# A change to a kernel

A Trainium2 kernel in raw Bass. Each change is traced through the code before it is run; then its result is given, and at the end why.

## The inputs

From the reference program:

~~~python
D_MODEL = 1024
BATCH = 1
SEQ = 512
DEPTH = 1
CONV_WIDTH = 512
CONV_KERNEL = 31
N_HEADS = 8
QK_NOPE_DIM = 64
QK_ROPE_DIM = 32
V_HEAD_DIM = 64
Q_LORA_RANK = 384
KV_LORA_RANK = 256
ROPE_THETA = 10000.0
Q_BLOCK = 128
QK_HEAD_DIM = QK_NOPE_DIM + QK_ROPE_DIM
MLA_WIDTH = N_HEADS * V_HEAD_DIM
D_FF = 2816
FFN_KERNEL = 3
N_BRANCHES = 2
NORM_EPS = 1e-6
IN_SPLITS = (2 * CONV_WIDTH, Q_LORA_RANK, KV_LORA_RANK, QK_ROPE_DIM, N_BRANCHES * D_MODEL)
D_IN = 2 * CONV_WIDTH + Q_LORA_RANK + KV_LORA_RANK + QK_ROPE_DIM + N_BRANCHES * D_MODEL
ATT_HEADS = 8
ATT_HEAD_DIM = 128
KV_LATENT = 256
IDX_HEADS = 8
IDX_DIM = 64
TOPK_MAX = 256
ATT_SCALE = ATT_HEAD_DIM ** -0.5
INDEX_SCALE = (IDX_HEADS ** -0.5) * (IDX_DIM ** -0.5)
DN_HEADS = 8
DN_DK = 128
DN_DV = 128
CONV_WIDTH_2 = 4
CHUNK = 64
N_GROUPS = 4
EXPERTS_PER_GROUP = 8
N_EXPERTS = N_GROUPS * EXPERTS_PER_GROUP
EXPERT_TOPK = 2
EXPERT_FF = 512
MOE_BLOCK = 128
LN_EPS = 1e-5
RMS_EPS = 1e-6
N_IN = sum(COL_SIZES)
def setup_inputs(seed=0):
    out = dict(first_inputs(seed))
    for name, value in second_inputs(seed + 1).items():
        if name != "x":
            out[name + "_2"] = value
    return out
def setup_inputs(seed=0):
    import zlib
    import numpy as np
    out = dict(_drawn_inputs(seed))
    spreads = {}
    factors = {'norm1_g': 4.662,
     'conv_dw_b': 3.056,
     'conv_ln_g': 4.217,
     'conv_ln_b': 4.872,
     'b_conv_out': 3.364,
     'q_norm_g': 8.0,
     'kv_norm_g': 8.0,
     'norm2_g': 3.224,
     'ffn_dw_b': 3.06,
     'b_ada_2': 3.941,
     'kv_norm_g_2': 8.0,
     'dn_norm_g_2': 26.552}
    for name, (base, spread) in spreads.items():
        noise = np.random.default_rng([zlib.crc32(name.encode()), seed]).standard_normal(out[name].shape)
        drawn = base * np.exp(spread * noise) if base else spread * noise
        out[name] = jnp.asarray(drawn.astype(out[name].dtype))
    for name, factor in factors.items():
        out[name] = (out[name] * factor).astype(out[name].dtype)
    return out
~~~

## The kernel

This version passes the check below. Parts that the changes do not touch are left out, as marked.

~~~python
from contextlib import ExitStack
import numpy as np
import concourse.bass as bass
from concourse import mybir
ACT = mybir.ActivationFunctionType
ALU = mybir.AluOpType
AX = mybir.AxisListType
F32 = mybir.dt.float32
I32 = mybir.dt.int32
U32 = mybir.dt.uint32
P = 128
S = 512
TT = S // P
D = 1024
DT = D // P
CW, CK = 512, 31
CT = CW // P
HPAD = CK // 2
H1, NOPE, ROPE, VD = 8, 64, 32, 64
QR, KVR = 384, 256
FF = 2816
FT = FF // P
RING = 4
CHUNK = 32
# ... lines 25 to 30 stand in the diff
        self.jobs = []
        self.number = {}
        self.emptied = {}
        self.count = {"act": 0, "dve": 0}
        self.first = {}
        self.last_user = {}
    def weights(self, blocks):
# ... lines 38 to 43 left out
    def job(self, name, i, engine, blocks=None, shared=None):
        n = len(self.jobs)
        self.jobs.append((name, i, engine))
        self.number[name, i] = n
        self.count[engine] += 1
        self.emptied[name, i] = (engine, self.count[engine])
        if blocks is not None:
            at, many = self.weights(blocks), len(blocks)
        elif shared is not None:
            at, many = shared
        else:
            return
        self.first[name, i] = at
        for c in range(at // CHUNK, (at + many - 1) // CHUNK + 1):
            self.last_user[c] = n
def column_blocks(weight, rows, cols):
    return [(weight, k, cols) for k in range(rows // P)]
def span(a, n=P):
    return ("cols", a, n)
# ... lines 63 to 69 left out
def plan_first(p):
    kr = 2 * CW + QR + KVR
    g0 = kr + ROPE
    p.job("ss1", 0, "act")
    for t in range(CT):
        p.job("cgate", t, "act", column_blocks("w_in", D, span(CW + t * P)))
        p.job("cval", t, "dve", column_blocks("w_in", D, span(t * P)))
    for t in range(QR // P):
        p.job("qc", t, "act", column_blocks("w_in", D, span(2 * CW + t * P)))
    for t in range(KVR // P):
        p.job("kvc", t, "act", column_blocks("w_in", D, span(2 * CW + QR + t * P)))
    p.job("ssq", 0, "act")
    p.job("kr", 0, "dve", column_blocks("w_in", D, ("rope", None, kr)))
    p.job("sskv", 0, "act")
    for h in range(H1):
        base = h * (NOPE + ROPE)
        p.job("uq", h, "dve", column_blocks("w_uq", QR, ("rope", base, base + NOPE)))
    for i in range(H1 // 2):
        p.job("uk", i, "act", column_blocks("w_ukv", KVR, ("pair", 2 * i * P, (2 * i + 1) * P)))
# ... lines 89 to 92 left out
    n = H1 * TT
    for i in range(n + 2):
        if i < n:
            p.job("sc", i, "act")
        if 1 <= i <= n:
            p.job("pt", i - 1, "act" if i % 2 else "dve")
        if i >= 2:
# ... lines 100 to 113 stand in the diff
    for t in range(FT):
        p.job("fg", t, "dve", column_blocks("w_ffn_up", D, span(t * P)))
        p.job("fu", t, "dve", column_blocks("w_ffn_up", D, span(FF + t * P)))
    for t in range(DT):
        p.job("fd", t, "dve", column_blocks("w_ffn_down", FF, span(t * P)))
    p.job("ssf", 0, "act")
def block_array(inputs, block):
# ... lines 121 to 168 left out
def vec_layout():
    at = 0
    for name, n in (("norm1_g", 8), ("conv_dw_w", CT * CK), ("conv_dw_b", CT), ("conv_ln_g", CT),
                    ("conv_ln_b", CT), ("b_conv_out", 8), ("q_norm_g", 3), ("kv_norm_g", 2),
# ... lines 173 to 180 left out
def vec_array(inputs):
# ... lines 182 to 187 left out
    for name, n in (("norm1_g", 8), ("conv_dw_b", CT), ("conv_ln_g", CT), ("conv_ln_b", CT),
                    ("b_conv_out", 8), ("q_norm_g", 3), ("kv_norm_g", 2), ("norm2_g", 8),
# ... lines 190 to 192 left out
    put("conv_dw_w", inputs["conv_dw_w"][0].reshape(CK, CT, P).transpose(2, 1, 0).reshape(P, -1))
# ... lines 194 to 205 left out
class Core:
    def __init__(self, nc, ctx, plan, args):
# ... lines 208 to 213 left out
        self.ones = self.sb("ones", [P, P])
        self.vecs = self.sb("vecs", [P, NVEC])
        self.cons = self.sb("cons", [P, 4 + DT])
        self.arena = self.sb("arena", [P, ARENA])
# ... lines 218 to 221 left out
        rows = nc.dram_tensor("expert_rows", [NB * SLOTS, D], F32, kind="Internal").ap()
# ... lines 223 to 231 left out
    def sem(self, name):
        if name not in self.sems:
            self.sems[name] = self.ctx.enter_context(self.nc.semaphore(name))
        return self.sems[name]
    def vec(self, name, i=0):
        at = VECS[name][0] + i
        return self.vecs[:, at:at + 1]
    def view(self, at, *shape):
        n = int(np.prod(shape))
        assert at + n <= ARENA, (at, n)
        v = self.arena[:, at:at + n]
        if len(shape) == 2:
            return v.rearrange("p (a b) -> p a b", a=shape[0])
        if len(shape) == 3:
            return v.rearrange("p (a b c) -> p a b c", a=shape[0], b=shape[1])
        return v
    def bank(self, name, i):
        return self.ps[:, self.plan.number[name, i] % BANKS, :]
    def reused(self, name, i):
        return self.plan.number[name, i] >= BANKS
    def bank_free(self, name, i):
        return self.put_away(*self.plan.jobs[self.plan.number[name, i] - BANKS][:2])
    def finished(self, name, i):
        return self.sem("job_done"), self.plan.number[name, i] + 1
    def put_away(self, name, i):
        who, value = self.plan.emptied[name, i]
        return self.sem("emptied_" + who), value
# ... lines 259 to 264 left out
    def emptied(self, who, name, i):
        self.given[who] += 1
        assert self.plan.emptied[name, i] == (who, self.given[who]), (name, i, who)
        return self.sem("emptied_" + who)
ARENA = 34936 + 64
X_, H_, BIG_ = 0, 4096, 8192
U_ = BIG_ + FT * S
CV_ = U_ + CT * (S + CK - 1)
C_ = CV_ + CT * S
SQ_ = C_ + 3072
RS_ = SQ_ + 4 * S
TAB_ = RS_ + S
TMP_ = TAB_ + S
# ... lines 278 to 283 stand in the diff
            sp.wait_ge(c.sem("job_done"), c.plan.last_user[n - RING] + 1)
        sp.dma_start(c.ring[:, n % RING, :], c.args["stream"][n]).then_inc(c.sem(f"weights{n % RING}"), 16)
def first_pe(c, pe):
    x, h = c.view(X_, DT, S), c.view(H_, DT, S)
    qn, kvn = c.view(C_, 3, S), c.view(C_ + 3 * S, 2, S)
    qT, kT, v = c.view(BIG_, H1, S), c.view(BIG_ + 4096, H1, S), c.view(BIG_ + 8192, TT, S)
    sq = c.view(SQ_, 4, S)
    prob, probT = c.view(TMP_, 2, S), c.view(TMP_ + 2 * S, 2, TT, P)
    o, oT = c.view(O_, TT, S), c.view(C_, TT, S)
    cv, mg, act = c.view(CV_, CT, S), c.view(BIG_, DT, S), c.view(BIG_, FT, S)
    sq_used = c.sem("squares_used")
    squares = [0, 0]
    def gemm(name, i, rhs, tiles, ready=None, since=0):
        if c.reused(name, i):
            pe.wait_ge(*c.bank_free(name, i))
        bank, at = c.bank(name, i), c.plan.first[name, i]
        for k in range(tiles):
            if k == 0 or (at + k) % CHUNK == 0:
                pe.wait_ge(*c.landed(at + k))
            if ready:
                pe.wait_ge(c.sem(ready), since + k + 1)
            m = pe.matmul(bank, c.weight(at + k), rhs(k), start=k == 0, stop=k == tiles - 1)
        m.then_inc(c.sem("job_done"), 1)
    def column_sum(name, k, tiles):
        if k == 0 and c.reused(name, 0):
            pe.wait_ge(*c.bank_free(name, 0))
        squares[0] += 1
        pe.wait_ge(c.sem("squares"), squares[0])
        m = pe.matmul(c.bank(name, 0), c.ones[:, :], sq[:, k % 4, :], start=k == 0, stop=k == tiles - 1)
        m.then_inc(c.sem("job_done") if k == tiles - 1 else sq_used, 1)
    def column_sums(name, tiles):
        for k in range(tiles):
            column_sum(name, k, tiles)
    pe.wait_ge(c.sem("constants"), 2)
    column_sums("ss1", DT)
    for t in range(CT):
        if t == 0:
            gemm("cgate", t, lambda k: c.view(HG_, DT, S)[:, k, :], DT, ready="h1")
        else:
            gemm("cgate", t, lambda k: h[:, k, :], DT)
        gemm("cval", t, lambda k: h[:, k, :], DT, ready=None if t else "h1", since=DT)
    for t in range(3):
        gemm("qc", t, lambda k: h[:, k, :], DT)
    for t in range(2):
        gemm("kvc", t, lambda k: h[:, k, :], DT)
    column_sums("ssq", 3)
    gemm("kr", 0, lambda k: h[:, k, :], DT)
    column_sums("sskv", 2)
    for i in range(H1):
        gemm("uq", i, lambda k: qn[:, k, :], 3, ready=None if i else "qn")
    pe.wait_ge(c.sem("kvn"), 2)
    for i in range(H1 // 2):
        gemm("uk", i, lambda k: kvn[:, k, :], 2)
    for t in range(TT):
        pe.wait_ge(*c.bank_free("v", t))
        bank = c.bank("v", t)
# ... lines 340 to 343 left out
        m.then_inc(c.sem("job_done"), 1)
    n = H1 * TT
    pe.wait_ge(c.sem("kr_spread"), H1)
    pe.wait_ge(*c.put_away("v", TT - 1))
    for i in range(n + 2):
        if i < n:
            hd, t = i // TT, i % TT
            pe.wait_ge(*c.bank_free("sc", i))
# ... lines 352 to 354 left out
            pe.matmul(bank, qT[0:96, hd, t * P:(t + 1) * P], kT[0:96, hd, :], start=True, stop=True) \
                .then_inc(c.sem("job_done"), 1)
        if 1 <= i <= n:
            pe.wait_ge(*c.bank_free("pt", i - 1))
# ... lines 359 to 362 left out
            m.then_inc(c.sem("job_done"), 1)
        if i >= 2:
            j = i - 2
            hd = j // TT
            pe.wait_ge(*c.bank_free("pv", j))
            bank = c.bank("pv", j)
            pe.wait_ge(*c.put_away("pt", j))
            for k in range(TT):
                m = pe.matmul(bank[:, 0:VD], probT[:, j % 2, k, :], v[:, k, hd * VD:(hd + 1) * VD],
                              start=k == 0, stop=k == TT - 1)
            m.then_inc(c.sem("job_done"), 1)
    for t in range(TT):
        pe.wait_ge(*c.bank_free("ot", t))
        bank = c.bank("ot", t)
        pe.wait_ge(*c.put_away("pv", n - TT + t))
# ... lines 378 to 398 stand in the diff
            column_sum("ss2", t - 2, DT)
    for k in (DT - 2, DT - 1):
        column_sum("ss2", k, DT)
    for t in range(FT):
        gemm("fg", t, lambda k: h[:, k, :], DT, ready=None if t else "h2")
        gemm("fu", t, lambda k: h[:, k, :], DT, ready=None if t else "h2", since=DT)
    pe.wait_ge(c.sem("act"), FT)
    for t in range(DT):
        gemm("fd", t, lambda k: act[:, k, :], FT)
# ... lines 408 to 411 left out
def first_act(c, a):
    x, h = c.view(X_, DT, S), c.view(H_, DT, S)
    qc, kvc, kr = c.view(C_, 3, S), c.view(C_ + 3 * S, 2, S), c.view(C_ + 5 * S, S)
    qT, kT, v = c.view(BIG_, H1, S), c.view(BIG_ + 4096, H1, S), c.view(BIG_ + 8192, TT, S)
    sq, tmp, rstd = c.view(SQ_, 4, S), c.view(TMP_, 6, S), c.view(RS_, S)
    prob, probT = c.view(TMP_, 2, S), c.view(TMP_ + 2 * S, 2, S)
    o, oT, cv = c.view(O_, TT, S), c.view(C_, TT, S), c.view(CV_, CT, S)
# ... lines 419 to 421 left out
    def squares(source, tiles, before=lambda k: None, tables=False):
        for k in range(tiles):
            if tables and k == tiles - 1:
                a.activation(nmax[:, 3:4], eps, ACT.Sqrt)
            before(k)
            if k >= 4:
                used[0] += 1
                a.wait_ge(c.sem("squares_used"), used[0])
            a.activation(sq[:, k % 4, :], source(k), ACT.Square).then_inc(c.sem("squares"), 1)
        used[0] += tiles - 1 - max(tiles - 4, 0)
    def root(name, width, out=None):
        a.wait_ge(*c.finished(name, 0))
        bank = c.bank(name, 0)
        a.activation(rstd if out is None else out, bank, ACT.Sqrt, bias=eps, scale=1.0 / width) \
            .then_inc(c.emptied("act", name, 0), 1)
# ... lines 437 to 440 left out
    squares(lambda k: x[:, k, :], DT)
    a.wait_ge(c.sem("angle"), 1)
    a.activation(c.view(TAB_, S)[64:P], c.view(TAB_, S)[64:P], ACT.Sin).then_inc(c.sem("table"), 1)
    root("ss1", D)
    for t in range(CT):
# ... lines 446 to 448 left out
        bank = c.bank("cgate", t)
        if t >= 2:
            a.wait_ge(*c.put_away("cval", t - 2))
        a.activation(tmp[:, t % 2, :], bank, ACT.Sigmoid).then_inc(c.emptied("act", "cgate", t), 1)
    for t in range(3):
        a.wait_ge(*c.finished("qc", t))
        bank = c.bank("qc", t)
        a.activation(sq[:, t, :], bank, ACT.Square).then_inc(c.sem("squares"), 1)
        a.activation(qc[:, t, :], bank, ACT.Copy).then_inc(c.emptied("act", "qc", t), 1)
    used[0] += 2
    a.wait_ge(c.sem("h1"), 2 * DT)
    for t in range(2):
        a.wait_ge(*c.finished("kvc", t))
        bank = c.bank("kvc", t)
        a.activation(kvc[:, t, :], bank, ACT.Copy).then_inc(c.emptied("act", "kvc", t), 1)
    root("ssq", QR)
    a.drain()
    for t in range(2):
        a.activation(sq[:, t, :], kvc[:, t, :], ACT.Square).then_inc(c.sem("squares"), 1)
    used[0] += 1
    root("sskv", KVR, c.view(TMP_ + 2 * S, S))
    for i in range(H1):
        a.wait_ge(*c.finished("uq", i))
        bank = c.bank("uq", i)
        a.activation(qT[0:NOPE, i, :], bank[0:NOPE], ACT.Copy, scale=(NOPE + ROPE) ** -0.5) \
            .then_inc(c.sem("q_plain"), 1)
    for i in range(H1 // 2):
        a.wait_ge(*c.finished("uk", i))
        bank = c.bank("uk", i)
        a.activation(kT[0:NOPE, 2 * i, :], bank[0:64], ACT.Copy)
        a.activation(kT[0:NOPE, 2 * i + 1, :], bank[64:P], ACT.Copy).then_inc(c.emptied("act", "uk", i), 1)
    for t in range(TT):
        a.wait_ge(*c.finished("v", t))
        bank = c.bank("v", t)
        a.activation(v[:, t, :], bank, ACT.Copy).then_inc(c.emptied("act", "v", t), 1)
    for rows in (c.xs_blocks, c.y_blocks[NE - LAST:NB]):
        a.dma_start(rows, c.args["zeros"].to_broadcast([rows.shape[0], SLOTS, D])).then_inc(c.sem("zeroed"), 16)
    n = H1 * TT
    a.wait_ge(c.sem("kvn"), 2)
    for i in range(n + 1):
        if i < n:
# ... lines 490 to 494 left out
            a.activation(prob[:, i % 2, :], bank, ACT.Exp, bias=nmax[:, i % 4:i % 4 + 1],
                         accum_out=rsum[:, i % 4:i % 4 + 1]).then_inc(c.emptied("act", "sc", i), 1)
        if i >= 1 and i % 2:
            j = i - 1
            a.wait_ge(*c.finished("pt", j))
            bank = c.bank("pt", j)
            if j >= 2:
                a.wait_ge(*c.finished("pv", j - 2))
            a.activation(probT[:, j % 2, :], bank, ACT.Copy).then_inc(c.emptied("act", "pt", j), 1)
    for t in range(TT):
        a.wait_ge(*c.finished("ot", t))
# ... lines 506 to 535 stand in the diff
    root("ss2", D)
    for t in range(FT):
        for j, name in enumerate(("fg", "fu")):
            f = t + j * FT
            a.wait_ge(*c.finished(name, t))
            if t == 0 and j == 0:
                a.wait_ge(c.sem("rescaled"), 2)
# ... lines 543 to 546 left out
            a.activation(tmp[:, 2 * (t % 2) + j, :], bank, ACT.Identity, bias=c.vec("ffn_dw_b", f),
                         scale=c.vecs[:, w + 1:w + 2]).then_inc(c.sem("middle_tap"), 1)
        a.wait_ge(*c.put_away("fg", t))
        a.activation(tmp[:, 2 * (t % 2), :], tmp[:, 2 * (t % 2), :], ACT.Silu).then_inc(c.sem("gate_silu"), 1)
    squares(lambda k: x[:, k, :], DT, lambda k: a.wait_ge(*c.put_away("fd", k)), True)
    a.wait_ge(c.sem("h2"), 2 * DT)
    root("ssf", D)
def first_dve(c, v):
    x, h = c.view(X_, DT, S), c.view(H_, DT, S)
    qc, kvc, kr = c.view(C_, 3, S), c.view(C_ + 3 * S, 2, S), c.view(C_ + 5 * S, S)
    qT = c.view(BIG_, H1, S)
    u, cv = c.view(U_, CT, S + CK - 1), c.view(CV_, CT, S)
    tmp, rstd, tab = c.view(TMP_, 6, S), c.view(RS_, S), c.view(TAB_, S)
    rstd_kv = c.view(TMP_ + 2 * S, S)
    probT, o = c.view(TMP_ + 2 * S, 2, S), c.view(O_, TT, S)
    mg, act = c.view(BIG_, DT, S), c.view(BIG_, FT, S)
    nmax, rsum, rinv = c.view(SM_, 4), c.view(SM_ + 4, 4), c.view(SM_ + 8, 4)
    def rows_times_root(out, source, gain, tiles, name, root):
        for k in range(tiles):
            v.scalar_tensor_tensor(out[:, k, :], source[:, k, :], c.vec(gain, k), root, ALU.mult, ALU.mult) \
# ... lines 567 to 569 left out
    ang, turns = tmp[64:P, 0, :], tmp[64:P, 1, :]
    v.tensor_copy(turns, c.view(TMP_ + 2 * S, S)[64:P].bitcast(I32))
    v.drain()
    v.tensor_scalar(ang, turns, c.vec("freq")[64:P], None, ALU.mult)
    v.drain()
    v.tensor_scalar(turns, ang, 1.0 / TWO_PI, c.vec("turn")[64:P], ALU.mult, ALU.add)
# ... lines 576 to 583 left out
    v.tensor_scalar(ang, ang, c.vec("phase")[64:P], float(np.float32(3.1415925)), ALU.add, ALU.min)
    v.drain()
    v.tensor_scalar(tab[64:P], ang, -float(np.float32(3.1415925)), None, ALU.max).then_inc(c.sem("angle"), 1)
    def rescale(name):
        v.wait_ge(*c.finished(name, 0))
        v.tensor_tensor(c.bank(name, 0), c.bank(name, 0), rstd, ALU.mult).then_inc(c.sem("rescaled"), 1)
    v.wait_ge(c.sem("x0"), 16)
    v.wait_ge(c.sem("x1"), 16)
    for k in range(DT):
        v.tensor_scalar(c.view(HG_, DT, S)[:, k, :], x[:, k, :], c.vec("norm1_g", k), None, ALU.mult) \
            .then_inc(c.sem("h1"), 1)
    v.wait_ge(*c.put_away("ss1", 0))
    v.reciprocal(rstd, rstd)
    v.drain()
    rows_times_root(h, x, "norm1_g", DT, "h1", rstd)
    rescale("cgate")
    v.wait_ge(c.sem("pads"), 1)
    for t in range(CT):
        v.wait_ge(*c.finished("cval", t))
        bank = c.bank("cval", t)
        v.wait_ge(*c.put_away("cgate", t))
        v.tensor_tensor(u[:, t, HPAD:HPAD + S], bank, tmp[:, t % 2, :], ALU.mult) \
            .then_inc(c.emptied("dve", "cval", t), 1)
    v.drain()
    def conv_taps():
        for j in range(CK):
            for t in range(CT):
                w = VECS["conv_dw_w"][0] + t * CK + j
                w = c.vecs[:, w:w + 1]
                if j == 0:
                    v.tensor_scalar(cv[:, t, :], u[:, t, 0:S], w, c.vec("conv_dw_b", t), ALU.mult, ALU.add)
                else:
                    m = v.scalar_tensor_tensor(cv[:, t, :], u[:, t, j:j + S], w, cv[:, t, :], ALU.mult, ALU.add)
                    if j == CK - 1:
                        m.then_inc(c.sem("conv"), 1)
            v.drain()
            yield
    taps = conv_taps()
    def rotate(bank, out, scale):
        v.scalar_tensor_tensor(out[64:96], bank[64:96], scale, tab[64:96], ALU.mult, ALU.mult)
        m = v.scalar_tensor_tensor(tmp[64:96, 5, :], bank[96:P], scale, tab[96:P], ALU.mult, ALU.mult)
        return m
    for _ in range(12):
        next(taps)
    v.wait_ge(c.sem("table"), 1)
    v.wait_ge(*c.put_away("ssq", 0))
    v.reciprocal(rstd, rstd)
    v.drain()
    rows_times_root(qc, qc, "q_norm_g", 3, "qn", rstd)
    v.wait_ge(*c.finished("kr", 0))
    bank = c.bank("kr", 0)
    rotate(bank, kr, 1.0).then_inc(c.emptied("dve", "kr", 0), 1)
    v.drain()
    v.tensor_tensor(kr[64:96], kr[64:96], tmp[64:96, 5, :], ALU.add).then_inc(c.sem("kr_turned"), 1)
    v.wait_ge(*c.put_away("sskv", 0))
    v.reciprocal(rstd_kv, rstd_kv)
    v.drain()
    rows_times_root(kvc, kvc, "kv_norm_g", 2, "kvn", rstd_kv)
    for i in range(H1):
        v.wait_ge(*c.finished("uq", i))
        bank = c.bank("uq", i)
        v.wait_ge(c.sem("q_plain"), i + 1)
        rotate(bank, qT[:, i, :], (NOPE + ROPE) ** -0.5)
        v.drain()
# ... lines 648 to 653 stand in the diff
        if i < n:
            v.wait_ge(*c.finished("sc", i))
            bank = c.bank("sc", i)
            v.tensor_reduce(nmax[:, i % 4:i % 4 + 1], bank, AX.X, ALU.max, negate=True).then_inc(c.sem("nmax"), 1)
        if 1 <= i <= n and i % 2 == 0:
            j = i - 1
            v.wait_ge(*c.finished("pt", j))
# ... lines 661 to 664 left out
        if i >= 2:
            j = i - 2
            hd, t = j // TT, j % TT
            v.wait_ge(*c.put_away("sc", j))
            v.reciprocal(rinv[:, j % 4:j % 4 + 1], rsum[:, j % 4:j % 4 + 1])
            v.drain()
            v.wait_ge(*c.finished("pv", j))
# ... lines 672 to 702 stand in the diff
        bank = c.bank("wo", t)
        v.tensor_tensor(x[:, t, :], x[:, t, :], bank, ALU.add).then_inc(c.emptied("dve", "wo", t), 1)
        v.drain()
        v.tensor_scalar(h[:, t, :], x[:, t, :], c.vec("norm2_g", t), None, ALU.mult).then_inc(c.sem("h2"), 1)
    v.wait_ge(*c.put_away("ss2", 0))
    v.reciprocal(rstd, rstd)
    v.drain()
    v.wait_ge(*c.finished("fg", 0))
    rows_times_root(h, x, "norm2_g", DT, "h2", rstd)
# ... lines 712 to 714 left out
    for t in range(FT):
        for j, name in enumerate(("fg", "fu")):
            f = t + j * FT
            w = VECS["ffn_dw_w"][0] + 3 * f
            out = tmp[:, 2 * (t % 2) + j, :]
# ... lines 720 to 728 left out
        v.tensor_tensor(act[:, t, :], tmp[:, 2 * (t % 2), :], tmp[:, 2 * (t % 2) + 1, :], ALU.mult) \
            .then_inc(c.sem("act"), 1)
        for _ in range(MOD_TILES * (t + 1) // FT - MOD_TILES * t // FT):
            next(ada, None)
    for _ in ada:
        pass
    for t in range(DT):
        v.wait_ge(*c.finished("fd", t))
        bank = c.bank("fd", t)
        v.tensor_tensor(x[:, t, :], x[:, t, :], bank, ALU.add).then_inc(c.emptied("dve", "fd", t), 1)
    v.wait_ge(*c.put_away("ssf", 0))
    v.reciprocal(rstd, rstd)
    v.drain()
    for k in range(DT):
        v.scalar_tensor_tensor(h[:, k, :], x[:, k, :], c.cons[:, 4 + k:5 + k], rstd, ALU.mult, ALU.mult) \
            .then_inc(c.sem("final_scaled"), 1)
    rows_times_root(x, x, "norm_f_g", DT, "block1", rstd)
def first_pool(c, g):
    kT, kr = c.view(BIG_ + 4096, H1, S), c.view(C_ + 5 * S, S)
    g.wait_ge(c.sem("kr_turned"), 1)
    for h in range(H1):
# ... lines 750 to 786 left out
def plan_second(p):
    w = "w_in_2"
    p.job("ki", 0, "act", column_blocks(w, D, ("pair", C_KI, C_KI)))
    for t in range(4):
        p.job("qi", t, "act", column_blocks(w, D, span(C_QI + t * P)))
    p.align(8)
    small = p.weights(column_blocks(w, D, ("small",)))
    for t in range(TT):
        p.job("sm", t, "act", shared=(small, 8))
    for t in range(2):
        p.job("ck", t, "act", column_blocks(w, D, span(C_CK + t * P)))
# ... lines 798 to 800 left out
    for h in range(HA):
        p.job("qa", h, "act", column_blocks(w, D, span(C_QA + h * P)))
# ... lines 803 to 822 left out
    for i, t in enumerate(DC_ORDER):
        p.job("dc", t, "dve", column_blocks(w, D, span(C_DN + t * P)))
# ... lines 825 to 867 left out
    for h in range(DH):
        p.job("z", h, "act", column_blocks(w, D, span(C_Z + h * P)))
    for b in range(2 * TT):
        p.job("oT", b, "dve")
    for t in range(DT):
        p.job("ga", t, "act", column_blocks(w, D, span(C_G + t * P)))
        p.job("ba", t, "dve", column_blocks("w_br_att_2", D, span(t * P)))
        p.job("gd", t, "act", column_blocks(w, D, span(C_G + D + t * P)))
        p.job("bd", t, "dve", column_blocks("w_br_dn_2", D, span(t * P)))
    p.align(CHUNK)
    wo = p.weights([("w_out_2", k, span(j * P)) for k in range(DT) for j in range(DT)])
# ... lines 879 to 896 left out
Q_, K_, V_, BA_ = B0, B0 + 4096, B0 + 8192, B0 + 12288
# ... lines 898 to 907 left out
LN_S, MV_S, ROOT_S, RSTD_S = 0, 48, 56, 60
# ... lines 909 to 919 left out
def sums(c, pe, name, tiles, source, counted, squares, used=True):
    pe.wait_ge(*c.bank_free(name[0], name[1]))
    bank = c.bank(name[0], name[1])
    for k in range(tiles):
        squares[0] += 1
        pe.wait_ge(c.sem(counted), squares[0])
        m = pe.matmul(bank, c.ones[:, :], source(k), start=k == 0, stop=k == tiles - 1)
        m.then_inc(c.sem("job_done") if k == tiles - 1 else c.sem("squares2_used"), 1)
def second_pe(c, pe):
# ... lines 929 to 934 left out
    done = c.sem("job_done")
    squares = [0]
    def gemm(name, i, rhs, tiles, ready=None):
        if c.reused(name, i):
            pe.wait_ge(*c.bank_free(name, i))
        bank, at = c.bank(name, i), c.plan.first[name, i]
        for k in range(tiles):
            if k == 0 or (at + k) % CHUNK == 0:
                pe.wait_ge(*c.landed(at + k))
            if ready:
                pe.wait_ge(c.sem(ready), k + 1)
            m = pe.matmul(bank, c.weight(at + k), rhs(k), start=k == 0, stop=k == tiles - 1)
        m.then_inc(c.sem("job_done"), 1)
    pe.wait_ge(c.sem("constants"), 2)
    gemm("ki", 0, lambda k: h[:, k, :], DT, ready="h")
    for t in range(4):
        gemm("qi", t, lambda k: h[:, k, :], DT)
    for t in range(TT):
        pe.wait_ge(*c.bank_free("sm", t))
        bank = c.bank("sm", t)
# ... lines 955 to 959 left out
    for t in range(2):
        gemm("ck", t, lambda k: h[:, k, :], DT)
    sums(c, pe, ("ssck", 0), 2, lambda k: sq[:, k, :], "squares2", squares)
    pe.wait_ge(*c.put_away("ki", 0))
    for i in range(3 * IH):
        t, hd = 1 + i // IH, i % IH
        r = 64 * (hd % 2)
        pe.wait_ge(*c.bank_free("is", i))
        bank = c.bank("is", i)
# ... lines 969 to 971 left out
    for i in range(HA):
        gemm("qa", i, lambda k: h[:, k, :], DT)
    pe.wait_ge(c.sem("ckn"), 2)
    for i in range(HA):
        gemm("kh", i, lambda k: ck[:, k, :], 2)
    for i in range(2 * TT):
        f, t = i // TT, i % TT
        pe.wait_ge(*c.bank_free("vh", i))
        bank = c.bank("vh", i)
# ... lines 981 to 986 left out
    for i in range(n + 2):
        if i < n:
            t, hd = i // HA, i % HA
            pe.wait_ge(*c.bank_free("s2", i))
# ... lines 991 to 995 left out
        if 1 <= i <= n:
            j = i - 1
            pe.wait_ge(*c.bank_free("p2", j))
# ... lines 999 to 1003 left out
        if i >= 2:
            j = i - 2
            t, hd = j // HA, j % HA
            pe.wait_ge(*c.bank_free("o2", j))
# ... lines 1008 to 1014 left out
            if hd == HA - 1:
                for f in range(2):
                    pe.wait_ge(*c.bank_free("y2", 2 * t + f))
# ... lines 1018 to 1023 left out
        if turns_x(i):
            j = i // 4
            pe.wait_ge(*c.bank_free("xt", j))
# ... lines 1027 to 1039 left out
    def each(name, b, f):
        pe.wait_ge(*c.bank_free(name, b))
        bank = c.bank(name, b)
# ... lines 1043 to 1053 left out
    for i, t in enumerate(DC_ORDER):
        gemm("dc", t, lambda k: h[:, k, :], DT)
        if 2 <= i < 18:
            u = DC_ORDER[i - 2]
            pe.wait_ge(*c.bank_free("l2", u))
            bank = c.bank("l2", u)
            squares[0] += 1
            pe.wait_ge(c.sem("squares2"), squares[0])
# ... lines 1062 to 1065 left out
        if i == 3:
            pe.wait_ge(c.sem("masks"), 1)
            pe.wait_ge(*c.bank_free("G", 0))
# ... lines 1069 to 1139 left out
    yT, mg = c.view(K_, DT, S), c.view(V_, DT, S)
# ... lines 1141 to 1149 left out
    def out_gemm(i):
        t, f = i // 2, i % 2
        pe.wait_ge(*c.bank_free("wo2", i))
        bank, at = c.bank("wo2", i), c.plan.first["wo2", i]
# ... lines 1154 to 1159 left out
    def turn_h3(t):
        for f in range(2):
            pe.wait_ge(*c.bank_free("ht", 2 * t + f))
# ... lines 1163 to 1168 left out
    def router(t):
        pe.wait_ge(*c.bank_free("rt", t))
        bank, turned = c.bank("rt", t), h3_turned(c, t)
# ... lines 1172 to 1189 left out
    pe.wait_ge(*c.bank_free("rank", 0))
# ... lines 1191 to 1199 left out
def second_act(c, a):
# ... lines 1201 to 1205 left out
    rstd = c.view(RS2_, S)
    sm = c.small
    sem = c.sem
    def put(name, i, out, func=ACT.Copy, cols=512, **kw):
        a.wait_ge(*c.finished(name, i))
        bank = c.bank(name, i)
        a.activation(out, bank[:, 0:cols], func, **kw).then_inc(c.emptied("act", name, i), 1)
    a.wait_ge(c.sem("mod"), 1)
    for k in range(DT):
        a.wait_ge(c.sem("final_scaled"), k + 1)
        a.activation(h[:, k, :], h[:, k, :], ACT.Identity, bias=c.mod[:, k:k + 1]).then_inc(sem("h"), 1)
# ... lines 1217 to 1219 left out
    for t in range(TT):
        a.wait_ge(*c.finished("sm", t))
        bank = c.bank("sm", t)
# ... lines 1223 to 1226 left out
        a.activation(tokens(sm, BETA_S)[:, t, :], bank[:, 16:24], ACT.Sigmoid).then_inc(c.emptied("act", "sm", t), 1)
    for t in range(2):
        a.wait_ge(*c.finished("ck", t))
        bank = c.bank("ck", t)
        a.activation(sq[:, t, :], bank, ACT.Square).then_inc(sem("squares2"), 1)
        a.activation(ck[:, t, :], bank, ACT.Copy).then_inc(c.emptied("act", "ck", t), 1)
# ... lines 1233 to 1240 left out
    tmp, nal = sm[:, TMP_S:TMP_S + 32], sm[:, NALOG_S:NALOG_S + 32]
# ... lines 1242 to 1255 left out
    for i in range(n + 2):
# ... lines 1257 to 1272 left out
        if i >= 2 and (i - 2) % HA == HA - 1:
            t = (i - 2) // HA
            for f in range(2):
                a.wait_ge(*c.finished("y2", 2 * t + f))
                bank = c.bank("y2", 2 * t + f)
                a.activation(yT[:, 4 * f:4 * f + 4, t * P:(t + 1) * P], bank.rearrange("p (j q) -> p j q", j=4),
                             ACT.Copy).then_inc(c.emptied("act", "y2", 2 * t + f), 1)
# ... lines 1280 to 1282 left out
    def decay_exps(b):
# ... lines 1284 to 1287 left out
        a.activation(lower, lower, ACT.Exp, scale=-1.0).then_inc(sem("decay_exps"), 1)
# ... lines 1289 to 1306 left out
    for i, t in enumerate(DC_ORDER):
        a.wait_ge(*c.finished("dc", t))
        bank = c.bank("dc", t)
# ... lines 1310 to 1315 left out
        a.activation(qkv[:, t, :], bank, ACT.Copy, scale=c.vecs[:, w + 3:w + 4]).then_inc(sem("last_tap"), 1)
        a.wait_ge(*c.put_away("dc", t))
        a.activation(qkv[:, t, :], qkv[:, t, :], ACT.Silu).then_inc(sem("qkv_silu"), 1)
# ... lines 1319 to 1354 left out
    for t in range(TT):
        pair, ahead = (2 * t, 2 * t + 1), (2 * t + 2, 2 * t + 3)
        for b in pair:
            a.wait_ge(*c.finished("vn", b))
            bank = c.bank("vn", b)
            g0 = 4 * (b % 2)
            a.activation(c.view(V_, DH, S)[:, g0:g0 + 4, t * P:(t + 1) * P], bank.rearrange("p (j q) -> p j q", j=4),
                         ACT.Copy).then_inc(c.emptied("act", "vn", b), 1)
# ... lines 1363 to 1367 left out
        for b in pair:
            a.wait_ge(*c.finished("o", b))
            bank = c.bank("o", b)
            g0 = 4 * (b % 2)
# ... lines 1372 to 1395 left out
    def root(t):
        a.wait_ge(c.sem("var_known"), t + 1)
        a.activation(sm[:, ROOT_S + t:ROOT_S + t + 1], sm[:, MV_S + 2 * t + 1:MV_S + 2 * t + 2], ACT.Sqrt,
                     bias=c.cons[:, 1:2]).then_inc(sem("rooted"), 1)
# ... lines 1400 to 1415 left out
def second_dve(c, v):
# ... lines 1417 to 1420 left out
    rstd = c.view(RS2_, S)
    sm, sem = c.small, c.sem
    v.wait_ge(*c.put_away("sm", TT - 1))
    v.wait_ge(c.sem("decay_params"), 32)
    araw, tmp, tmp2 = sm[:, ARAW_S:ARAW_S + 32], sm[:, TMP_S:TMP_S + 32], sm[:, TMP2_S:TMP2_S + 32]
# ... lines 1426 to 1429 left out
    v.tensor_tensor(tmp, tmp, araw, ALU.max).then_inc(sem("a_abs"), 1)
# ... lines 1431 to 1455 left out
    for _ in range(TOPK // 8):
# ... lines 1457 to 1509 left out
    def per_head(table, b):
        g0 = 4 * (b % 2)
# ... lines 1512 to 1519 left out
    def part(rows, b):
        g0 = 4 * (b % 2)
# ... lines 1522 to 1524 left out
        bank = c.bank("gb", b)
# ... lines 1526 to 1534 left out
        bank = c.bank("kk", b)
# ... lines 1536 to 1542 left out
        bank = c.bank("qk", b)
# ... lines 1544 to 1571 left out
    for i, t in enumerate(DC_ORDER):
# ... lines 1573 to 1577 left out
        bank = c.bank("dc", t)
# ... lines 1579 to 1586 left out
        if i == 4:
            v.wait_ge(*c.put_away("G", 0))
            v.tensor_tensor(sm[:, ET_S:ET_S + 32], last, cum, ALU.subtract).then_inc(sem("g_tail"), 1)
        if i == 10:
# ... lines 1591 to 1593 left out
            v.reciprocal(rk, rk).then_inc(sem("k_root"), 1)
# ... lines 1595 to 1613 left out
    for _ in steps:
# ... lines 1615 to 1675 left out
    for b in range(2 * TT):
        t, g0 = b // 2, 4 * (b % 2)
# ... lines 1678 to 1680 left out
    for b in range(2 * TT):
        t, g0 = b // 2, 4 * (b % 2)
        v.wait_ge(*c.finished("oT", b))
        bank = c.bank("oT", b)
# ... lines 1685 to 1687 left out
    gate, mg, tmp = c.view(BA_ + 4096, 4, S), c.view(V_, DT, S), c.view(BA_ + 6144, S)
    for t in range(DT):
        v.wait_ge(*c.put_away("ga", t))
        v.wait_ge(*c.finished("ba", t))
        bank = c.bank("ba", t)
        v.tensor_tensor(mg[:, t, :], bank, gate[:, t % 2, :], ALU.mult).then_inc(c.emptied("dve", "ba", t), 1)
        v.wait_ge(*c.put_away("gd", t))
        v.wait_ge(*c.finished("bd", t))
        bank = c.bank("bd", t)
        v.tensor_tensor(tmp, bank, gate[:, 2 + t % 2, :], ALU.mult)
        v.drain()
        v.tensor_tensor(mg[:, t, :], mg[:, t, :], tmp, ALU.add).then_inc(c.emptied("dve", "bd", t), 1)
# ... lines 1700 to 1705 left out
    for t in range(TT):
        mean, rstd = sm[:, MV_S + 2 * t:MV_S + 2 * t + 1], sm[:, RSTD_S + t:RSTD_S + t + 1]
# ... lines 1708 to 1856 left out
def modulation_act(c, a):
    row = c.view(ADA_, D)
    a.wait_ge(c.sem("condition_in"), 16)
    a.activation(row, row, ACT.Silu).then_inc(c.sem("condition"), 1)
# ... lines 1861 to 1878 left out
def route_dve(c, v):
# ... lines 1880 to 1920 left out
    v.tensor_tensor(ex[:, 16:20], m2, m1, ALU.subtract).then_inc(c.sem("route_exp"), 1)
# ... lines 1922 to 1928 left out
    bank = c.bank("rank", 0)
# ... lines 1930 to 2086 left out
def experts_sp(c, sp):
    chunks = len(c.plan.blocks) // CHUNK
    def load(n, part):
        sp.dma_start(expert_place(c, n, part), c.args["experts"][n, part]).then_inc(c.sem(f"expert{part}_{n % 3}"), 16)
    sp.wait_ge(*c.finished("P1", 2 * TT - 1))
    load(1, 1)
    for i in range(2):
        sp.wait_ge(c.sem("job_done"), c.plan.last_user[chunks - 4 + i] + 1)
# ... lines 2095 to 2131 left out
def experts_pe(c, pe):
# ... lines 2133 to 2186 left out
    for n in range(NE):
        if n >= 2:
            pe.wait_ge(c.sem("hidden"), n - 1)
        expert_products(c, pe, n, n % 2, turned_view(c, n % 4),
                        lambda part: (c.sem(f"expert{part}_{n % 3}"), 16 * (n // 3 + 1)), c.sem("gate_up_done"),
# ... lines 2192 to 2209 left out
def experts_act(c, a):
    def rows(p, side):
# ... lines 2212 to 2214 left out
        bank = c.ps[:, T_BANK + side, :].rearrange("p (k e s) -> p k e s", k=4, e=2)
        for e in range(2):
            a.activation(turned_view(c, (2 * p + e) % 4)[:, :, side * SLOTS:(side + 1) * SLOTS], bank[:, :, e, :],
                         ACT.Copy).then_inc(c.sem("rows_copied"), 1)
    def body(i):
        a.wait_ge(c.sem("over_turned"), i + 1)
        a.activation(c.view(XST_ + OVER_TURNED * 512, 512), c.ps[:, T_BANK, :], ACT.Copy) \
# ... lines 2222 to 2224 left out
        a.activation(c.view(SG_, HALF), c.ps[:, GU_BANK, 0:HALF], ACT.Silu).then_inc(c.sem("over_silu"), 1)
# ... lines 2226 to 2228 left out
    for n in range(NE):
# ... lines 2230 to 2232 left out
        a.activation(c.view(SG_ + n % 2 * HALF, HALF), c.ps[:, GU_BANK + n % 2, 0:HALF], ACT.Silu) \
# ... lines 2234 to 2238 left out
    for e in range(LAST):
        a.wait_ge(c.sem("turned"), e + 1)
        a.activation(c.view(GT_ + 512 * e, 512), c.ps[:, T_BANK + e, :], ACT.Copy).then_inc(c.sem("turned_copied"), 1)
# ... lines 2242 to 2356 left out
def final_act(c, a):
    fin = c.small[:, FIN_S:FIN_S + 20]
    a.activation(fin[:, 8:9], c.cons[:, 1:2], ACT.Sqrt)
    for t in range(TT):
# ... lines 2361 to 2363 left out
        a.activation(z, sum_bank(c, t), ACT.Copy, accum_out=fin[:, 12 + t:13 + t])
        a.drain()
        a.activation(fin[:, t:t + 1], fin[:, 12 + t:13 + t], ACT.Copy, scale=-1.0 / D).then_inc(c.sem("mean_known"), 1)
        a.drain()
        a.activation(c.view(Y0_ROWS + t * D, D), z, ACT.Square, bias=fin[:, t:t + 1], accum_out=fin[:, 4 + t:5 + t])
        a.drain()
        a.activation(fin[:, 8 + t:9 + t], fin[:, 4 + t:5 + t], ACT.Sqrt, bias=c.cons[:, 1:2], scale=1.0 / D) \
            .then_inc(c.sem("last_root"), 1)
def final_dve(c, v):
# ... lines 2373 to 2375 left out
    for t in range(TT):
# ... lines 2377 to 2380 left out
        v.reciprocal(fin[:, 16 + t:17 + t], fin[:, 8 + t:9 + t])
        v.drain()
        v.scalar_tensor_tensor(z, y1, fin[:, 16 + t:17 + t], lnb, ALU.mult, ALU.add).then_inc(c.sem("finished"), 1)
# ... lines 2384 to 2396 left out
        sp.wait_ge(c.sem("finished"), t + 1)
        sp.dma_start(c.args["out"][t * P:(t + 1) * P, :], c.view(Z_ + t * D, D)).then_inc(c.sem("stored"), 16)
    sp.wait_ge(c.sem("stored"), 16 * TT)
def constants_pool(c, g):
    g.memset(c.cons[:, 0:1], EPS)
    g.memset(c.view(U_, CT * (S + CK - 1)), 0.0).then_inc(c.sem("pads"), 1)
    g.memset(c.ones[:, :], 1.0).then_inc(c.sem("constants"), 1)
    g.drain()
    g.affine_select(out=c.ident[:, :], in_=c.ones[:, :], compare_op=ALU.is_equal, fill=0.0, base=0,
                    pattern=[[-1, P]], channel_multiplier=1).then_inc(c.sem("constants"), 1)
def program(nc, plan, args):
    with ExitStack() as ctx:
# ... lines 2409 to 2411 left out
        def _(pe):
# ... lines 2413 to 2416 left out
        def _(act):
# ... lines 2418 to 2422 left out
        def _(dve):
            first_dve(c, dve)
            dve.drain()
            second_dve(c, dve)
            route_dve(c, dve)
            experts_dve(c, dve)
            final_dve(c, dve)
        @block.gpsimd
# ... lines 2431 to 2437 stand in the diff
            experts_pool(c, pool)
            final_pool(c, pool)
        @block.sync
        def _(sp):
            x = c.view(X_, DT, S)
            for k in range(2):
                sp.dma_start(x[:, 4 * k:4 * k + 4, :], args["xT"][:, 4 * k:4 * k + 4, :]).then_inc(c.sem(f"x{k}"), 16)
# ... lines 2445 to 2483 left out
~~~

## The check

Each version is built for the chip and then run in the instruction-level simulator with its race detector on. The run must end, and the outputs must be finite and agree with the reference within bounds. A version can fail by a data race, a semaphore race, a deadlock, NaN or inf, wrong values, a read of memory that it has not written, or a refusal by the build. The simulator fills memory that was never written with NaN and refuses most reads of bytes that still belong to an earlier tile.

## Change 1, to the kernel above

~~~diff
--- before.py
+++ after.py
@@ -25,6 +25,7 @@
 BANKS = 8
 EPS = 1e-6
 TWO_PI = 2.0 * np.pi
+MEAN_AT = 3
 class Plan:
     def __init__(self):
         self.blocks = []
@@ -100,14 +101,16 @@
             p.job("pv", i - 2, "dve")
     for t in range(TT):
         p.job("ot", t, "act")
-    p.job("cmean", 0, "act")
     for t in range(DT):
         p.job("g1", t, "act", column_blocks("w_in", D, span(g0 + t * P)))
-        if t == 0:
+        p.job("g2", t, "act", column_blocks("w_in", D, span(g0 + D + t * P)))
+        p.job("mo", t, "dve", column_blocks("w_mla_out", H1 * VD, span(t * P)))
+        if t == MEAN_AT:
+            p.job("cmean", 0, "act")
+        if t == MEAN_AT + 1:
             p.job("cvar", 0, "act")
-        p.job("g2", t, "act", column_blocks("w_in", D, span(g0 + D + t * P)))
+    for t in range(DT):
         p.job("co", t, "dve", column_blocks("w_conv_out", CW, span(t * P)))
-        p.job("mo", t, "dve", column_blocks("w_mla_out", H1 * VD, span(t * P)))
     for t in range(DT):
         p.job("wo", t, "dve", column_blocks("w_out", D, span(t * P)))
     p.job("ss2", 0, "act")
@@ -278,6 +281,7 @@
 O_ = TMP_ + 6 * S
 SM_ = O_ + 2048
 HG_ = BIG_
+G1_ = BIG_ + 4096
 def load_weights(c, sp):
     for n in range(len(c.plan.blocks) // CHUNK):
         if n >= RING:
@@ -378,21 +382,23 @@
         for j in range(TT):
             m = pe.transpose(bank[:, j * P:(j + 1) * P], o[:, t, j * P:(j + 1) * P], c.ident[:, :])
         m.then_inc(c.sem("job_done"), 1)
-    pe.wait_ge(*c.bank_free("cmean", 0))
-    bank = c.bank("cmean", 0)
-    pe.wait_ge(c.sem("conv"), CT)
-    for k in range(CT):
-        m = pe.matmul(bank, c.ones[:, :], cv[:, k, :], start=k == 0, stop=k == CT - 1)
-    m.then_inc(c.sem("job_done"), 1)
     for t in range(DT):
         gemm("g1", t, lambda k: h[:, k, :], DT)
-        if t == 0:
-            column_sums("cvar", CT)
         gemm("g2", t, lambda k: h[:, k, :], DT)
-        gemm("co", t, lambda k: cv[:, k, :], CT, ready=None if t else "cn")
         pe.wait_ge(*c.put_away("ot", TT - 1))
         gemm("mo", t, lambda k: oT[:, k, :], TT)
-    pe.wait_ge(*c.put_away("mo", DT - 1))
+        if t == MEAN_AT:
+            pe.wait_ge(*c.bank_free("cmean", 0))
+            bank = c.bank("cmean", 0)
+            pe.wait_ge(c.sem("conv"), CT)
+            for k in range(CT):
+                m = pe.matmul(bank, c.ones[:, :], cv[:, k, :], start=k == 0, stop=k == CT - 1)
+            m.then_inc(c.sem("job_done"), 1)
+        if t == MEAN_AT + 1:
+            column_sums("cvar", CT)
+    for t in range(DT):
+        gemm("co", t, lambda k: cv[:, k, :], CT, ready=None if t else "cn")
+    pe.wait_ge(*c.put_away("co", DT - 1))
     for t in range(DT):
         gemm("wo", t, lambda k: mg[:, k, :], DT)
         if t >= 2:
@@ -506,30 +512,27 @@
         bank = c.bank("ot", t)
         a.activation(oT[:, :, t * P:(t + 1) * P], bank.rearrange("p (j q) -> p j q", j=TT), ACT.Copy) \
             .then_inc(c.emptied("act", "ot", t), 1)
-    a.wait_ge(*c.finished("cmean", 0))
-    bank = c.bank("cmean", 0)
-    a.activation(tmp[:, 4, :], bank, ACT.Copy, scale=1.0 / CW).then_inc(c.emptied("act", "cmean", 0), 1)
-    squares(lambda k: cv[:, k, :], CT, lambda k: a.wait_ge(c.sem("centred"), k + 1))
-    a.wait_ge(*c.finished("g1", 0))
-    bank = c.bank("g1", 0)
-    a.activation(tmp[:, 0, :], bank, ACT.Sigmoid).then_inc(c.emptied("act", "g1", 0), 1)
-    root("cvar", CW)
-    for k in range(CT):
-        a.wait_ge(c.sem("scaled"), k + 1)
-        a.activation(cv[:, k, :], cv[:, k, :], ACT.Silu, bias=c.vec("conv_ln_b", k), scale=c.vec("conv_ln_g", k)) \
-            .then_inc(c.sem("cn"), 1)
     for t in range(DT):
-        if t:
-            a.wait_ge(*c.finished("g1", t))
-            bank = c.bank("g1", t)
-            if t >= 2:
-                a.wait_ge(*c.put_away("co", t - 2))
-            a.activation(tmp[:, t % 2, :], bank, ACT.Sigmoid).then_inc(c.emptied("act", "g1", t), 1)
+        a.wait_ge(*c.finished("g1", t))
+        bank = c.bank("g1", t)
+        a.activation(c.view(G1_, DT, S)[:, t, :], bank, ACT.Sigmoid).then_inc(c.emptied("act", "g1", t), 1)
         a.wait_ge(*c.finished("g2", t))
         bank = c.bank("g2", t)
         if t >= 2:
             a.wait_ge(*c.put_away("mo", t - 2))
         a.activation(tmp[:, 2 + t % 2, :], bank, ACT.Sigmoid).then_inc(c.emptied("act", "g2", t), 1)
+        if t == MEAN_AT:
+            a.wait_ge(*c.finished("cmean", 0))
+            bank = c.bank("cmean", 0)
+            a.activation(tmp[:, 4, :], bank, ACT.Copy, scale=1.0 / CW).then_inc(c.emptied("act", "cmean", 0), 1)
+            squares(lambda k: cv[:, k, :], CT, lambda k: a.wait_ge(c.sem("centred"), k + 1))
+        if t == MEAN_AT + 1:
+            root("cvar", CW)
+        if t == MEAN_AT + 2:
+            for k in range(CT):
+                a.wait_ge(c.sem("scaled"), k + 1)
+                a.activation(cv[:, k, :], cv[:, k, :], ACT.Silu, bias=c.vec("conv_ln_b", k), scale=c.vec("conv_ln_g", k)) \
+                    .then_inc(c.sem("cn"), 1)
     modulation_act(c, a)
     squares(lambda k: x[:, k, :], DT, lambda k: a.wait_ge(*c.put_away("wo", k)), True)
     a.wait_ge(c.sem("scaled"), CT)
@@ -648,6 +651,7 @@
         v.tensor_tensor(qT[64:96, i, :], qT[64:96, i, :], tmp[64:96, 5, :], ALU.add) \
             .then_inc(c.emptied("dve", "uq", i), 1)
         v.drain()
+    for _ in range(4):
         next(taps)
     n = H1 * TT
     for i in range(n + 2):
@@ -672,31 +676,31 @@
             bank = c.bank("pv", j)
             v.tensor_scalar(o[:, t, hd * VD:(hd + 1) * VD], bank[:, 0:VD], rinv[:, j % 4:j % 4 + 1], None, ALU.mult) \
                 .then_inc(c.emptied("dve", "pv", j), 1)
-        if i % 2 == 0:
+    v.wait_ge(*c.put_away("ot", TT - 1))
+    for t in range(DT):
+        v.wait_ge(*c.finished("mo", t))
+        bank = c.bank("mo", t)
+        v.wait_ge(*c.put_away("g2", t))
+        v.tensor_tensor(mg[:, t, :], bank, tmp[:, 2 + t % 2, :], ALU.mult).then_inc(c.emptied("dve", "mo", t), 1)
+        for _ in range(5):
             next(taps, None)
-    for _ in taps:
-        pass
-    v.wait_ge(*c.put_away("cmean", 0))
-    for k in range(CT):
-        v.tensor_tensor(cv[:, k, :], cv[:, k, :], tmp[:, 4, :], ALU.subtract).then_inc(c.sem("centred"), 1)
-    v.wait_ge(*c.put_away("cvar", 0))
-    v.reciprocal(rstd, rstd)
-    v.drain()
-    for k in range(CT):
-        v.tensor_tensor(cv[:, k, :], cv[:, k, :], rstd, ALU.mult).then_inc(c.sem("scaled"), 1)
-    v.wait_ge(*c.put_away("ot", TT - 1))
+        if t == MEAN_AT:
+            v.wait_ge(*c.put_away("cmean", 0))
+            for k in range(CT):
+                v.tensor_tensor(cv[:, k, :], cv[:, k, :], tmp[:, 4, :], ALU.subtract).then_inc(c.sem("centred"), 1)
+        if t == MEAN_AT + 1:
+            v.wait_ge(*c.put_away("cvar", 0))
+            v.reciprocal(rstd, rstd)
+            v.drain()
+            for k in range(CT):
+                v.tensor_tensor(cv[:, k, :], cv[:, k, :], rstd, ALU.mult).then_inc(c.sem("scaled"), 1)
     for t in range(DT):
         v.wait_ge(*c.finished("co", t))
         bank = c.bank("co", t)
         v.wait_ge(*c.put_away("g1", t))
-        v.scalar_tensor_tensor(mg[:, t, :], bank, c.vec("b_conv_out", t), tmp[:, t % 2, :], ALU.add, ALU.mult) \
-            .then_inc(c.emptied("dve", "co", t), 1)
-        v.wait_ge(*c.finished("mo", t))
-        bank = c.bank("mo", t)
-        v.wait_ge(*c.put_away("g2", t))
-        v.tensor_tensor(tmp[:, 4, :], bank, tmp[:, 2 + t % 2, :], ALU.mult)
+        v.scalar_tensor_tensor(tmp[:, 4, :], bank, c.vec("b_conv_out", t), c.view(G1_, DT, S)[:, t, :], ALU.add, ALU.mult)
         v.drain()
-        v.tensor_tensor(mg[:, t, :], mg[:, t, :], tmp[:, 4, :], ALU.add).then_inc(c.emptied("dve", "mo", t), 1)
+        v.tensor_tensor(mg[:, t, :], mg[:, t, :], tmp[:, 4, :], ALU.add).then_inc(c.emptied("dve", "co", t), 1)
         v.drain()
     for t in range(DT):
         v.wait_ge(*c.finished("wo", t))
@@ -2431,7 +2435,7 @@
         def _(pool):
             constants_pool(c, pool)
             first_pool(c, pool)
-            pool.wait_ge(*c.put_away("mo", DT - 1))
+            pool.wait_ge(*c.put_away("co", DT - 1))
             modulation_pool(c, pool)
             second_pool(c, pool)
             route_pool(c, pool)
~~~

### Trace

1. The diff by hunk.
 - Constant `MEAN_AT = 3`.
 - Plan: each t now books g1, g2, mo. cmean follows mo 3, cvar follows mo 4, and the eight co jobs come after the loop.
 - `G1_ = BIG_ + 4096`, an arena view of 8 x 512 words.
 - PE: the same reordering, and the wait before `wo` names co instead of mo.
 - Act: the g1 sigmoid goes to G1_. cmean and squares move to t=3, root to t=4, the Silu on cv to t=5.
 - DVE, uq loop: one tap per head becomes four taps after the loop.
 - DVE, attention loop: its taps go. A mo loop writes mg with five taps per trip, and a co loop adds into mg.
 - Pool: waits for co 7.

2. Plan against issue order. Counting from g1 0 as 0: mo t = 3t+2 up to mo 3 = 11, cmean 12, g1 4 = 13, g2 4 = 14, mo 4 = 15, cvar 16, g1 5 = 17, g2 5 = 18, mo 5 = 19, g1 6 = 20, g2 6 = 21, mo 6 = 22, g1 7 = 23, g2 7 = 24, mo 7 = 25, co 0..7 = 26..33. PE issues exactly this. Act empties g1 3, g2 3, cmean, g1 4, g2 4, cvar, g1 5, as planned. DVE empties mo 0..7 and then co 0..7, as planned. The assert in `emptied` therefore holds. The totals of jobs and of weight blocks are unchanged (2 + 32 jobs), so later numbers, banks and chunk alignment do not shift. The stream follows plan order, and `last_user` is overwritten with ever larger n, so the ring stays consistent.

3. Tap count. CK = 31. The first call site makes 12 and the new one 4, giving 16. The mo trips give 21 at t=0, 26 at t=1, 31 at t=2. The 31st `next` runs j=30, which carries the four `conv` increments, then the drain. At t=3, `next(taps, None)` finds the generator exhausted and returns None. All taps are thus issued before `centred` at t=3, and `pe.wait_ge(c.sem("conv"), CT)` can be met after mo 3.

4. Did removed taps supply drains that something needed? The uq loop keeps its own `v.drain()` after the add, so tmp[5] is safe for the next `rotate`. In attention, rinv is written, drained and then read by the multiply into o. Each tap still ends in its own drain, so the next tap reads settled cv. Closed.

5. Does the ring of waits at t=3..5 close on itself?
 - PE cmean (12) needs job 4 (g2 1, act) and `conv`. DVE reaches the end of the taps after mo 2, which needs only g2 2.
 - Act at t=3: g2 3 needs mo 1; then finished cmean; tmp[4] written; then `centred`.
 - DVE at t=3: mo 3, then put_away cmean, then four `centred`. Act puts cmean away before it waits for `centred`.
 - PE meanwhile issues g1 4 (needs job 5, mo 1), g2 4 (job 6), mo 4 (job 7), then cvar (16, needs job 8 = mo 2) and `squares`, which act raises.
 - Act at t=4: g2 4 needs mo 2; root needs cvar finished. DVE at t=4 empties mo 4, then waits for cvar.
 - PE: g1 5 needs 9, g2 5 needs 10, mo 5 (19) needs mo 3. All are reached.
 - Act at t=5: g2 5 needs mo 3, then `scaled`, which DVE raises after cvar.
 - co 0 (26) needs job 18 (g2 5), plus `cn` 1..4. Act supplied g2 5 before the Silus. Job 24 (g2 7) gates co 6 and needs only mo 5. No cycle.

6. Pool and modulation. `modulation_act` sits after the t loop on act and waits for `condition_in`. If that depends on pool, which now waits for co 7, does co 7 depend on act later? It needs g1 7, g2 7's bank and `cn`, all before `modulation_act` in act's program. No cycle. The lines that issue `condition_in` and define ADA_ are left out. The pool wait moved from the old last DVE job of this phase to the new last one, so it is no weaker.

7. G1_ bytes. BIG_ = 8192, so G1_ covers 12288..16384 and mg covers 8192..12288: disjoint, and both below U_ = 19456. G1_ lies on kT. The last reader of kT is the PE scores; act waits `finished("ot", t)`, later in PE order, before its first g1 write, and the Trainium skill's tensor engine page says matmuls complete in program order. Pool's writes into kT precede those scores by `kr_spread`. v at 16384 is untouched.

8. mg lies on qT. DVE waits `put_away("ot", TT - 1)` before its first mg write, after all scores. g2 writes tmp[2], tmp[3], the probT slots; ot finished implies all pv read them. Reuse waits for mo t-2, whose increment is on the instruction that reads the slot.

9. Is G1 written before it is read? co t waits `put_away("g1", t)`, whose increment is on the sigmoid. Each t has its own slot, so act needs no reuse wait, and dropping `put_away("co", t - 2)` is harmless. The later view `act` covers the same bytes, but DVE writes it after its own co reads and the following drains.

10. mg read-modify-write on DVE. The Trainium skill's VectorE page says the automatic pipeline flush does not protect a same-engine read after write. mo 7 writes mg[7] with no drain following, since the taps are exhausted. co 0 first writes tmp[4], then `v.drain()`, and only then reads any mg. Every mg slice and tmp[4] are settled. The drain also finishes the read of the co bank before `emptied` is raised on the add. Closed.

11. cv and tmp[4]. PE's cmean read ends before DVE subtracts, through put_away cmean. Act squares after `centred`; DVE scales after put_away cvar, with the reciprocal and a drain between the centring write and the scaling read. Act's Silu waits `scaled`, PE's co waits `cn`. tmp[4] holds the mean until `centred`, and DVE itself reuses it only in the co loop. sq has four slots for four tiles; its earlier readers finished long before. rstd's last reader before ss2 is still covered by `a.wait_ge(c.sem("scaled"), CT)`.

12. Counters. `squares_used` gets 3 from cvar and `used[0]` grows by 3; order against ss2 is unchanged. PE `wo` waits for co 7, the last mg write.

13. Operands and values. The new products take one PSUM bank and SBUF tensors into SBUF, legal for VectorE. The result is mo*g2 + (co + bias)*g1, the same sum in another order.

14. No fault was found. The riskiest new access is the read of mg after the undrained mo 7 write, closed by the `v.drain()` before the add; next is G1_ over kT, closed by act's wait on ot. The remaining doubt is in omitted modulation lines. A pass is forecast.

Verdict before the run: it passes the check (chance of passing: 90 in 100).

### Result

The version passed the check. It also gave the right result on a Trainium2 chip.

## Why change 1 passed

A near version failed with a data race:

~~~text
RaceCondition: Single-core race (core 0)
WRITE(arena) without proper synchronization with prior op READ(arena) which is PE instruction #646, but this WRITE is only synchronized with PE instructions through #637. The current op is SDMA packets on SWDGE queue 0 (qPoolDynamic) engines 0,1,2,3,4,5,6,7,8,9,10,11,12,13,14,15 (#1 on engine 0).
Prior Instruction I-1096 :  PE Matmult wait:S[weights2]>=48 out=[dt.float32@banks_set+512:[[4096, 128], [1, 512]]] in=[dt.float32@arena_set+21624:[[35000, 128], [1, 512]], dt.float32@ring_set+8192:[[16384, 128], [1, 128]]] start_tensor_calc=True stop_tensor_calc=False tile_size=(128, 128) tile_position=(0, 0) 
[cut]
~~~

From that version to this one:

~~~diff
--- before.py
+++ after.py
@@ -282,5 +282,5 @@
 SM_ = O_ + 2048
 HG_ = BIG_
-G1_ = BIG_
+G1_ = BIG_ + 4096
 def load_weights(c, sp):
     for n in range(len(c.plan.blocks) // CHUNK):
@@ -2436,5 +2436,5 @@
             constants_pool(c, pool)
             first_pool(c, pool)
-            pool.wait_ge(*c.put_away("mo", DT - 1))
+            pool.wait_ge(*c.put_away("co", DT - 1))
             modulation_pool(c, pool)
             second_pool(c, pool)
~~~

The order of the phase changed. The old order ended each trip with `mo`, so a wait for `mo` 7 also covered every `co` read of `cv`. Now all eight `co` products follow `mo` 7, and Pool must wait for the last of them: `pool.wait_ge(*c.put_away("co", DT - 1))`. That wait needs DVE to have read the bank of `co` 7, whose `job_done` comes after the last PE read of `cv`.

The near version still waited for `mo` 7. Its message names a Pool-queue DMA write into the arena against a PE matmul reading `arena_set+21624`. That is `CV_` = 19456 + 4 * 542, tile 0, with a streamed weight and `start` true, stop false. Its output is bank 1. 133 jobs precede `g1` 0, so `co` 2 is job 161, bank 1. PE #637 as the end of `mo` 7 and four matmuls per `co` put #646 at the same place, so `co` 2 is very likely the reader. The write most likely comes from `modulation_pool`, whose lines are left out.

The other differing line, `G1_ = BIG_`, would lay the sigmoids on `mg`, and DVE would overwrite slot t before `co` t reads it: likely wrong values, not run by itself. `BIG_ + 4096` keeps 12288..16384 apart from 8192..12288.

The trace in hindsight. The forecast was right. Steps 2, 5, 7 and 10 carried it: plan order, no wait cycle, G1_ disjoint from `mg`, and the drain before `mg` is read back. Step 6 did judge the Pool wait, calling it "no weaker", but did not say what it guards: `cv`, still read by eight `co` products after `mo` 7. Step 14 ranked the `mg` read and G1_ over kT as riskiest and left this out, so the main risk was closed only in part. Step 6 left the modulation lines open; the pass settles that no deadlock or race arose there in the simulator, and the separate chip run gave the right result.

To carry over. When a reordering changes which job comes last in a phase, check every cross-engine wait that stood for the end of the phase, Pool's included, against the last reader of each buffer that is written over next.
